# A change to a kernel

A Trainium2 kernel in raw Bass. Each change is traced through the code before it is run; then its result is given, and at the end why.

## The inputs

From the reference program:

~~~python
D_MODEL = 1024
BATCH = 1
SEQ = 256
DEPTH = 2
HEAD_DIM = 64
N_HEADS_A = 4
N_HEADS_B = 4
N_HEADS_C = 4
N_HEADS_D = 4
N_KV_D = 2
DIFF_DIM = HEAD_DIM // 2
IDX_HEADS = 8
IDX_DIM = 64
TOPK_MAX = 256
WINDOW = 128
BLOCK = 128
D_FF = 4 * D_MODEL
D_PLE = 256
ROPE_THETA = 10000.0
EPS = 1e-6
NEG_INF = -1e30
MIX_WIDTH = (N_HEADS_A + N_HEADS_B + N_HEADS_C + N_HEADS_D) * HEAD_DIM
SPLIT_WIDTHS = (
    N_HEADS_A * HEAD_DIM, N_HEADS_A * HEAD_DIM, N_HEADS_A * HEAD_DIM,
    IDX_HEADS * IDX_DIM, IDX_DIM, IDX_HEADS,
    N_HEADS_B * HEAD_DIM, N_HEADS_B * HEAD_DIM, N_HEADS_B * HEAD_DIM,
    N_HEADS_B,
    N_HEADS_C * HEAD_DIM, N_HEADS_C * HEAD_DIM, N_HEADS_C * HEAD_DIM,
    N_HEADS_D * HEAD_DIM, N_KV_D * HEAD_DIM, N_KV_D * HEAD_DIM,
)
D_IN = sum(SPLIT_WIDTHS)
ATTN_GROUPS = ((128, 1), (512, 4), (2048, 16))
N_GROUPS = len(ATTN_GROUPS)
HEADS_PER_GROUP = 6
N_ATTN_HEADS = N_GROUPS * HEADS_PER_GROUP
ATTN_WIDTH = N_ATTN_HEADS * HEAD_DIM
def setup_inputs(seed=0):
    out = dict(first_inputs(seed))
    for name, value in second_inputs(seed + 1).items():
        if name != "x":
            out[name + "_2"] = value
    return out
def setup_inputs(seed=0):
    import zlib
    import numpy as np
    out = dict(_drawn_inputs(seed))
    spreads = {}
    factors = {'lambda_q2': 5.467,
     'diff_subln': 2.851,
     'norm_pre_mlp': 2.765,
     'norm_post_mlp': 2.983,
     'rel_bias_2': 8.0,
     'b_in_2': 8.0,
     'sinks': 4.735}
    for name, (base, spread) in spreads.items():
        noise = np.random.default_rng([zlib.crc32(name.encode()), seed]).standard_normal(out[name].shape)
        drawn = base * np.exp(spread * noise) if base else spread * noise
        out[name] = __import__('jax').numpy.asarray(drawn.astype(out[name].dtype))
    for name, factor in factors.items():
        out[name] = (out[name] * factor).astype(out[name].dtype)
    return out
~~~

## The kernel

This version passes the check below. Parts that the changes do not touch are left out, as marked.

~~~python
import math
from contextlib import ExitStack
import numpy as np
import concourse.bass as bass
from concourse import mybir
F32 = mybir.dt.float32
F32R = mybir.dt.float32r
BF16 = mybir.dt.bfloat16
I32 = mybir.dt.int32
ALU = mybir.AluOpType
ACT = mybir.ActivationFunctionType
AX = mybir.AxisListType
P = 128
DM = 1024
S = 256
TILES = S // P
DEPTH = 2
KB = DM // P
COLS = 512
UK = 4
UNIT = UK * COLS
RAW = 4
PARTS = 2
HD = 64
EPS = 1e-6
LN_EPS = 1e-5
NEG = -1e30
# ... lines 28 to 30 left out
A_Q, A_K, A_V, A_IQ, A_IK, A_IW = 0, 256, 512, 768, 1280, 1344
B_Q, B_K, B_V, B_F = 1352, 1608, 1864, 2120
C_Q, C_K, C_V = 2124, 2380, 2636
D_Q, D_K, D_V = 2892, 3148, 3276
D_IN = 3404
# ... lines 36 to 41 left out
ATTN_W = 1152
HG = 6
GROUPS = ((128, 1), (512, 4), (2048, 16))
RQ0 = 3 * ATTN_W
SEG1 = 7
LAST2 = RQ0 - 6 * COLS
IN2 = 11648
RH, RDV = 4, 512
YA_W = 384
# ... lines 51 to 53 left out
V_RET, V_GATE, V_AP, V_RP, V_OUT, V_FFN, UNITS2 = 14, 30, 46, 48, 56, 60, 104
T_QK, T_JOB, T_MIX, T_N2, T_P, T_MLP, T_PX, TS1 = 4, 11, 30, 34, 38, 40, 56, 60
T2_QK, T2_JOB, T2_YA, T2_RET, T2_YB, T2_M, T2_FX, T2_FFN, TS2 = 4, 13, 31, 34, 42, 50, 54, 58, 80
# ... lines 57 to 70 stand in the diff
    if t <= T2_QK:
        return t
    return t - (T2_YA - T2_QK) - (0 if t <= T2_RET else T2_YB - T2_RET)
class Tally:
    def __init__(self, sem, per, credit=0, step=1):
        self.sem, self.per, self.credit, self.step = sem, per, credit, step
    def at(self, blk, layer, k):
        base = self.credit + (DEPTH * self.per[0] if blk else 0)
        return layer * (self.per[blk] * self.step) + (k + base) * self.step
def constants():
    i = np.arange(P)
    c = {}
    ident = np.eye(P, dtype=np.float32)
    tri = (np.arange(S)[:, None] <= np.arange(S)[None, :]).astype(np.float32)
# ... lines 85 to 91 stand in the diff
                             np.where(i[None] > i[:, None], 0.0, NEG)], 1).astype(np.float32)
# ... lines 93 to 100 left out
    c["c_rot"] = np.ascontiguousarray(np.stack([tile_rows(np.cos(ang)), tile_rows(np.sin(ang))], 1)).astype(np.float32)
# ... lines 102 to 109 left out
    ok = np.concatenate([np.tile((dist >= 0) & (d <= w) & (d % s == 0), (HG, 1)) for w, s in GROUPS])
    c["c_onehot"] = onehot
    c["c_ok"] = np.stack([ok.astype(np.float32), np.where(ok, 0.0, NEG).astype(np.float32)], 1)
    lam0 = np.array([0.8 - 0.6 * math.exp(-0.3 * n) for n in range(DEPTH)])
# ... lines 114 to 120 stand in the diff
        def psum(name, shape):
            return ctx.enter_context(nc.psum_tensor(name, shape, F32))
        def sem(name):
            return ctx.enter_context(nc.semaphore(name))
# ... lines 125 to 128 left out
        XH = sb("XH", [P, KB, S], F32R)
        XL = sb("XL", [P, KB, S], F32R)
        MH = sb("MH", [P, UK, S], F32R)
        ML = sb("ML", [P, UK, S], F32R)
        YH = sb("YH", [P, KB, S], F32R)
        YL = sb("YL", [P, KB, S], F32R)
        gains = sb("gains", [P, 2, DM])
        arena = sb("arena", [P, 17100])
        def room(lo, *dims):
            n = int(np.prod(dims))
            ap = arena[:, lo:lo + n]
            if len(dims) == 1:
                return ap
            names = "abcd"[:len(dims)]
            kw = {names[i]: dims[i] for i in range(1, len(dims))}
            return ap.rearrange(f"p ({' '.join(names)}) -> p {' '.join(names)}", **kw)
        Z = room(0, TILES, D_IN)
        DUP = room(6808, TILES, 384)
        QT = room(7576, 21, S)
        PR = room(12952, 2, 4, S)
        PT = room(15000, 2, TILES, 512)
# ... lines 150 to 156 left out
        TMP = room(2048, TILES, COLS)
# ... lines 158 to 173 stand in the diff
        TMP2 = room(12288, TILES, COLS)
        H2 = room(0, TILES, 256)
        swap = sb("swap", [P, 2, COLS])
        BIN = swap[:]
# ... lines 178 to 188 stand in the diff
        freq = sb("freq", [P, 96])
# ... lines 190 to 199 left out
        mx, nm, ls = (sb(n, [P, 12, 4]) for n in ("mx", "nm", "ls"))
        rl, es, ds_ = (sb(n, [P, 12, 4]) for n in ("rl", "es", "ds_"))
# ... lines 202 to 207 left out
        G = psum("G", [P, 4, 512])
        T = psum("T", [P, 2, 512])
        A = psum("A", [P, 2, 512])
# ... lines 211 to 214 left out
        s_used = Tally(sem("s_used"), (UNITS1, UNITS2), credit=PARTS)
        s_half = Tally(sem("s_half"), (2, 2))
        s_evac = Tally(sem("s_evac"), (CH1, 29), credit=2)
        s_t = Tally(sem("s_t"), (TS1, TS2))
        s_thi = Tally(sem("s_thi"), (TS1 - 26, TS2 - 35))
        s_tfree = Tally(sem("s_tfree"), (TS1, TS2), credit=2)
        s_x = Tally(sem("s_x"), (3, 2), credit=1)
# ... lines 222 to 237 left out
        s_log = Tally(sem("s_log"), (len(JOBS1), len(JOBS2)))
        s_nm = Tally(sem("s_nm"), (len(JOBS1), len(JOBS2)))
        s_exp = Tally(sem("s_exp"), (len(JOBS1), len(JOBS2)), credit=2)
        s_pv = Tally(sem("s_pv"), (len(JOBS1), len(JOBS2)))
        s_o = Tally(sem("s_o"), (len(JOBS1), len(JOBS2)), credit=2)
# ... lines 243 to 245 left out
        s_gain = Tally(sem("s_gain"), (2, 4), step=16)
        s_p = Tally(sem("s_p"), (1, 0), step=16)
        s_pp = Tally(sem("s_pp"), (2, 0), credit=2)
# ... lines 249 to 255 stand in the diff
        s_ro = Tally(sem("s_ro"), (0, RH))
# ... lines 257 to 263 left out
        s_const3 = sem("s_const3")
# ... lines 265 to 268 left out
        s_sin = sem("s_sin")
# ... lines 270 to 279 stand in the diff
                sp.wait_ge(s_lo.sem, s_lo.at(blk, L, u - RAW + 1))
                dst = raw[:, slot, 0:kb * cols].rearrange("p (k n) -> p k n", n=cols)
                return sp.dma_start(dst, src).then_inc(s_raw[slot].sem, 16)
# ... lines 283 to 285 left out
            def const(dst, src, sem_=s_const):
                sp.dma_start(dst, src).then_inc(sem_, 16)
# ... lines 288 to 335 left out
            with sp.Fori(0, DEPTH) as L:
# ... lines 337 to 349 left out
                    w_in_chunks(i, 0, 0, 0)
# ... lines 351 to 376 stand in the diff
# ... lines 377 to 419 left out
        def size(blk, c):
# ... lines 421 to 424 left out
            if c in (V_AP, V_AP + 1):
# ... lines 426 to 434 stand in the diff
# ... lines 435 to 445 left out
        def pair(n):
            return A[:, :, :] if n == 2 else G[:, 2 * n:2 * n + 2, :]
        @block.tensor
        def _(pe):
# ... lines 450 to 467 left out
            def bank_pair(n, cols=COLS):
                return lambda m: pair(n)[:, m, 0:cols]
            def chunk(blk, L, i, c, group, cols=COLS, hx=XH, lx=XL):
                for k in range(2):
                    unit(blk, L, i, c + k, hx, lx, UK * k, UK, cols, bank_pair(group, cols), k == 0, k == 1)
            def transposes(blk, L, i, t, blocks):
                pe.wait_ge(s_tfree.sem, s_tfree.at(blk, L, 2 * i + t - 1))
                for n, src in enumerate(blocks):
                    tr = nc.tensor.transpose(T[:, t % 2, n * P:(n + 1) * P], src, ident[:])
                tr.then_inc(s_t.sem, 1)
            def both(src, blocks):
                return [src[:, m, b * P:(b + 1) * P] for b in blocks for m in range(TILES)]
            def first_chunk(blk, L, c, t, xh, x, group=0):
                for k, (ready, n) in enumerate(((s_xh, xh), (s_x, x))):
                    pe.wait_ge(ready.sem, ready.at(blk, L, n))
                    turn(blk, L, 0, t + 2 * k, X[:, :, k * COLS:(k + 1) * COLS], UK)
                for k in range(2):
                    pe.wait_ge(s_tfree.sem, s_tfree.at(blk, L, t + 2 + 2 * k))
                    unit(blk, L, 0, c + k, XH, XL, UK * k, UK, COLS, bank_pair(group), k == 0, k == 1)
            def second_chunk(blk, L, c, between):
                unit(blk, L, 0, c, XH, XL, 0, UK, COLS, bank_pair(0), True, False)
                between()
                unit(blk, L, 0, c + 1, XH, XL, UK, UK, COLS, bank_pair(0), False, True)
            def turn(blk, L, i, t, src, nblocks, per=2):
                for b in range(0, nblocks, per):
                    transposes(blk, L, i, t + b // per, both(src, range(b, min(b + per, nblocks))))
            def job_outputs(blk, L, q, jobs, t0):
                kind, m, x = jobs[q]
                pe.wait_ge(s_tfree.sem, s_tfree.at(blk, L, t0 + job_end(jobs, q)))
# ... lines 497 to 521 stand in the diff
            pe.wait_ge(s_xin, 64)
            pe.wait_ge(s_bvec, 1)
            def logits1(L, q):
                kind, m, x = JOBS1[q]
# ... lines 526 to 529 left out
                if kind in "CD":
# ... lines 531 to 537 stand in the diff
                    dst = logit(q, u)
                    if kind == "C":
                        qb, kb = 13 + u // 2, 15 + u // 2
                        part = slice(32 * (2 * x + u % 2), 32 * (2 * x + u % 2) + 32)
# ... lines 542 to 555 left out
# ... lines 556 to 574 stand in the diff
                    if beside:
                        beside(q, False)
                    if q < len(jobs):
                        logits(L, q)
                    if beside:
                        beside(q, True)
                    if 1 <= q <= len(jobs):
                        job_turn(blk, L, q - 1, jobs, t0, probs)
                    if q >= 2:
                        job_outputs(blk, L, q - 2, jobs, t0)
# ... lines 585 to 680 left out
            with pe.Fori(0, DEPTH) as L:
                def w_in_chunk(i, c, u):
                    pe.wait_ge(s_evac.sem, s_evac.at(1, L, 2 * i + c - 1))
                    chunk(1, L, i, u, c % 2)
                first_chunk(1, L, 0, 0, 0, 0)
                with pe.Fori(0, 2) as i:
                    for c in range(1, 3):
# ... lines 688 to 703 stand in the diff
                            o = A[:, h % 2, 0:S] if kt == 0 else A[:, h % 2, S:S + P]
                            mm = nc.tensor.matmul(o, QTR[:, 8 + 2 * h + b, kt * P:(kt + 1) * P],
                                                  QTR[:, 2 * h + b, kt * P:S], start=b == 0, stop=b == 1)
                    mm.then_inc(s_sc.sem, 1)
                def outputs(h):
                    v = lambda kt: VR[:, kt, h * RDV:(h + 1) * RDV]
# ... lines 710 to 723 stand in the diff
# ... lines 724 to 782 left out
        def _(act):
            def act_(out_, in_, func, **kw):
                return nc.scalar.activation(out_, in_, func, **kw)
            def hi(blk, L, i, c):
                n, slot = size(blk, c), c % RAW
                act.wait_ge(s_raw[slot].sem, landed(blk, L, i, c))
                act.wait_ge(s_used.sem, s_used.at(blk, L, 4 * i + c - 1))
                act_(whi[:, c % PARTS, 0:n], raw[:, slot, 0:n], ACT.Copy).then_inc(s_hi.sem, 1)
            def his(blk, L, i, *cs):
                for c in cs:
                    hi(blk, L, i, c)
# ... lines 794 to 805 left out
            def turn_copy(blk, L, t, n, dst):
                for b in range(0, n, 2):
# ... lines 808 to 810 left out
                    act_(dst[:, b:b + k, :], T[:, tt % 2, 0:k * S].rearrange("p (k s) -> p k s", s=S),
                         ACT.Copy).then_inc(s_tfree.sem, 1)
            def root(blk, L, k, norm, n):
                act.wait_ge(s_ms.sem, s_ms.at(blk, L, k))
                act_(stat[:, 1, norm, 0:n], stat[:, 0, norm, 0:n], ACT.Sqrt).then_inc(s_sd.sem, 1)
            def exps(blk, L, q, jobs, probs):
# ... lines 817 to 840 stand in the diff
                const(subln, a["diff_subln"].rearrange("l n -> (l n)").partition_broadcast(P))
            act.sem_inc(s_exp.sem, s_exp.credit)
            act.wait_ge(s_tab, 1)
            act_(lsum, lsum, ACT.Exp).then_inc(s_le, 1)
# ... lines 845 to 847 left out
# ... lines 848 to 856 stand in the diff
                hi(0, L, 0, 0)
                turn_hi(0, L, 0, 2, UK, XH[:, UK:KB], gain=prec[:, 0, UK:KB])
                hi(0, L, 0, 1)
                act.wait_ge(s_x.sem, s_x.at(0, L, 0))
# ... lines 861 to 864 left out
                def project(i, c, cols=COLS):
                    act.wait_ge(s_used.sem, s_used.at(0, L, 4 * i + 2 * c + 2))
                    for m in range(TILES):
                        dst = Z[:, m, c * COLS:c * COLS + cols] if isinstance(i, int) else \
                            Z[:, m, bass.ds(i * 1024 + c * COLS, cols)]
                        src = pair(2 if c == CH1 - 1 else c % 2)[:, m, 0:cols]
                        ins = act_(dst, src, ACT.Copy, scale=stat[:, 2, 0, m:m + 1])
                    ins.then_inc(s_evac.sem, 1)
# ... lines 873 to 934 left out
                def inner(i, j, used, bank=0):
                    act.wait_ge(s_used.sem, s_used.at(0, L, 4 * i + used))
                    for m in range(TILES):
                        ins = act_(H[:, m, :], pair(bank)[:, m, :], ACT.Relu, scale=stat[:, 2, 3, m:m + 1])
# ... lines 939 to 945 stand in the diff
# ... lines 946 to 969 left out
            with act.Fori(0, DEPTH) as L:
# ... lines 971 to 974 left out
# ... lines 975 to 988 stand in the diff
                    act.wait_ge(s_evac.sem, s_evac.at(1, L, c + 1))
                    act_(dst, src, func).then_inc(s_sz.sem, 1)
# ... lines 991 to 1031 left out
                root(1, L, 6, 3, 2)
# ... lines 1033 to 1039 stand in the diff
                tt(lamv[:, n * 128:n * 128 + 64], lamv[:, n * 128:n * 128 + 64], lamv[:, n * 128 + 64:n * 128 + 128], ALU.mult)
            pool.drain()
            half = 16
# ... lines 1043 to 1068 left out
            with pool.Fori(0, DEPTH) as L:
# ... lines 1070 to 1077 left out
                ts(cur[:, 8:12], cur[:, 4:8], 1.0 / SCALE["D"], None, ALU.mult).then_inc(s_cur.sem, 1)
# ... lines 1079 to 1089 left out
                pool.wait_ge(s_evac.sem, s_evac.at(0, L, CH1))
                rope(pool, nc.gpsimd, RTP, D_K, 2, HD, 0)
                pool.drain()
                for kv in range(2):
                    for r in range(2):
# ... lines 1095 to 1100 stand in the diff
            def lo(blk, L, i, c):
                n, slot = size(blk, c), c % RAW
                dve.wait_ge(s_hi.sem, s_hi.at(blk, L, 4 * i + c + 1))
                tt(wlo[:, c % PARTS, 0:n], raw[:, slot, 0:n], whi[:, c % PARTS, 0:n].bitcast(F32),
                   ALU.subtract).then_inc(s_lo.sem, 1)
            def los(blk, L, i, *cs):
                for c in cs:
                    lo(blk, L, i, c)
# ... lines 1109 to 1129 left out
            def prep(blk, L, q, jobs):
# ... lines 1131 to 1141 stand in the diff
                if kind == "D":
# ... lines 1143 to 1145 left out
                if kind == "D":
# ... lines 1147 to 1155 stand in the diff
                    nc.vector.tensor_copy(dst[:, q % 2, kt, 0:w], T[:, t % 2, 0:w]).then_inc(s_tfree.sem, 1)
# ... lines 1157 to 1168 stand in the diff
                nc.vector.reciprocal(rl[:, q, :], ls[:, q, :])
                dve.drain()
                src = A[:, q % 2, 0:4 * HD].rearrange("p (u d) -> p u d", d=HD)
# ... lines 1172 to 1184 left out
            def run_jobs(blk, L, jobs, t0, dst, beside=None):
                for q in range(len(jobs) + 2):
                    if q < len(jobs):
                        prep(blk, L, q, jobs)
                    if 1 <= q <= len(jobs):
                        copy_turned(blk, L, q - 1, jobs, t0, dst)
                    if q >= 2:
                        outputs(blk, L, q - 2, jobs)
                    if beside:
                        beside(q)
# ... lines 1195 to 1211 left out
                stt(out=sind[:], in0=turns, scalar=-c, in1=sind[:], op0=ALU.mult, op1=ALU.add)
# ... lines 1213 to 1230 stand in the diff
            dve.drain()
            dve.sem_inc(s_xh.sem, 1)
            dve.sem_inc(s_x.sem, 1)
# ... lines 1234 to 1246 left out
            with dve.Fori(0, DEPTH) as L:
# ... lines 1248 to 1252 left out
                invert(0, L, 1, 0, 2).then_inc(s_rs.sem, 1)
# ... lines 1254 to 1260 stand in the diff
                for r in range(2):
# ... lines 1262 to 1306 left out
                    ts(LF[:, 4], LF[:, 3], -1.0 / SCALE["B"], None, ALU.mult).then_inc(s_lf.sem, 1)
# ... lines 1308 to 1318 left out
                def beside(q):
                    if q == 0:
                        lo(0, L, 0, 13)
                    elif q == 3:
                        dve.wait_ge(s_evac.sem, s_evac.at(0, L, CH1))
                        rope(dve, nc.vector, RT, D_Q, 4, HD, 0).then_inc(s_rope.sem, 1)
                    if q in (0, 1, 4, 5):
                        pick(1, TOPK // 4)
                    if q == 5:
                        mask(1)
                    elif q in (6, 7):
                        lo(0, L, 0, 8 + q)
# ... lines 1331 to 1405 left out
            with dve.Fori(0, DEPTH) as L:
                turn_lo(1, L, 0, 0, KB, XH, XL)
                los(1, L, 0, 0, 1)
# ... lines 1409 to 1433 stand in the diff
                    cos, sin = (rot[:, n].unsqueeze(2).to_broadcast([P, TILES, 2, P]) for n in range(2))
                    u = RTR[:]
                    tt(u[:, 0], x2, sin, ALU.mult)
                    tt(u[:, 1], x1, sin, ALU.mult)
                    dve.drain()
                    tt(x1, x1, cos, ALU.mult)
                    tt(x2, x2, cos, ALU.mult)
                    dve.drain()
# ... lines 1442 to 1459 stand in the diff
                        decayed(2 * (c - 12) + 1)
# ... lines 1461 to 1586 left out
~~~

## The check

Each version is built for the chip and then run in the instruction-level simulator with its race detector on. The run must end, and the outputs must be finite and agree with the reference within bounds. A version can fail by a data race, a semaphore race, a deadlock, NaN or inf, wrong values, a read of memory that it has not written, or a refusal by the build. The simulator fills memory that was never written with NaN and refuses most reads of bytes that still belong to an earlier tile.

## Change 1, to the kernel above

~~~diff
--- before.py
+++ after.py
@@ -57,14 +57,17 @@
 JOBS1 = [("B", 0, 0), ("A", 0, 0), ("B", 1, 0), ("C", 0, 0), ("C", 1, 0), ("C", 0, 1), ("C", 1, 1),
          ("A", 1, 0), ("D", 0, 0), ("D", 1, 0)]
 Q_TURN_C, Q_TURN_D = 1, 5
-JOBS2 = [("E", m, h) for h in range(HG) for m in range(TILES)]
+JOBS2 = [("E", m, pair) for pair in range(HG // 2) for m in range(TILES)]
+ATT_UNITS = 8
 MIXCOL = {"A": 0, "B": 256, "C": 512, "D": 768}
 SCALE = {"A": HD ** -0.5, "B": HD ** -0.5, "C": (HD // 2) ** -0.5, "D": HD ** -0.5, "E": HD ** -0.5}
 def job_banks(jobs, q):
-    between = 2 * (q >= Q_TURN_C) + 2 * (q >= Q_TURN_D) if jobs is JOBS1 else 0
+    if jobs is JOBS2:
+        return sum(2 * (m + 1) for _, m, _ in jobs[:q])
+    between = 2 * (q >= Q_TURN_C) + 2 * (q >= Q_TURN_D)
     return sum(m + 1 for _, m, _ in jobs[:q]) + between
 def job_end(jobs, q):
-    return job_banks(jobs, q) + jobs[q][1] + 1
+    return job_banks(jobs, q) + (2 if jobs is JOBS2 else 1) * (jobs[q][1] + 1)
 def split_no(blk, t):
     if blk == 0:
         return t if t <= T_QK else t - (T_MIX - T_QK)
@@ -85,7 +88,6 @@
     causal = np.where(np.arange(S)[None, :] <= np.arange(S)[:, None], 0.0, NEG).astype(np.float32)
     tile_rows = lambda a: np.ascontiguousarray(a.reshape(TILES, P, -1).transpose(1, 0, 2))
     c["c_ident"] = ident
-    c["c_flip"] = np.ascontiguousarray(ident[::-1])
     c["c_tri"] = tile_rows(tri)
     c["c_causal"] = tile_rows(causal)
     c["c_masks"] = np.stack([np.where(i[None] <= i[:, None], 0.0, NEG),
@@ -114,7 +116,7 @@
     c["c_lam"] = np.concatenate([lam0, 1.0 - lam0]).astype(np.float32)
     return c
 def program(nc, a, out):
-    bias_rows = nc.dram_tensor("bias_rows", (2, 18, 512), F32R, kind="Internal").ap()
+    bias_rows = nc.dram_tensor("bias_rows", (18, P, 512), F32, kind="Internal").ap()
     with ExitStack() as ctx:
         def sb(name, shape, dt=F32):
             return ctx.enter_context(nc.sbuf_tensor(name, shape, dt))
@@ -158,16 +160,18 @@
         PP = room(4096, TILES, DM)
         SG = room(8192, TILES, COLS)
         PB = room(14400, TILES, D_PLE)
-        Z2 = room(0, TILES, RQ0)
+        ZQK = room(0, TILES, 2 * ATTN_W)
+        ZV = room(4608, TILES, ATTN_W)
         QT2 = room(6912, 18, S)
-        PR2 = room(11520, 2, 3, S)
-        PT2 = room(13056, 2, TILES, 384)
+        PR2 = room(11520, 2, 3, P), room(12288, 2, 3, S)
+        PT2 = room(13824, 2, 1, 384), room(14592, 2, TILES, 384)
+        YA = room(16128, TILES, YA_W)
         BR = YH, YL
         QK = room(0, TILES, 2048)
         VR = room(4096, TILES, 2048)
         QTR = room(8192, 16, S)
         SCT = room(12288, RH, 384)
-        RTR = room(13056, 2, TILES, 2, P)
+        RTR = gains[:].rearrange("p a b -> p (a b)")[:, 0:1024].rearrange("p (a m h d) -> p a m h d", a=2, m=TILES, h=2)
         GZ = room(8192, TILES, COLS)
         SZ = room(9216, TILES, COLS)
         M = room(10240, TILES, DM)
@@ -178,11 +182,12 @@
         tri = swap[:, 0].rearrange("p (m s) -> p m s", m=TILES)
         causal = swap[:, 1].rearrange("p (m s) -> p m s", m=TILES)
         ident = sb("ident", [P, P])
-        flip = sb("flip", [P, P], F32R)
         identb = sb("identb", [P, P], BF16)
         maskb = sb("maskb", [P, 2, P], BF16)
         amask = sb("amask", [P, TILES, S], BF16)
         decay = sb("decay", [P, RH, 2, P])
+        rowsb = decay[0:18].rearrange("p a b c -> p (a b c)")[:, 0:512]
+        rowsb_of = lambda g: decay[HG * g:HG * g + HG].rearrange("p a b c -> p (a b c)")[:, 0:512]
         rot = sb("rot", [P, 2, TILES, P])
         cosd = sb("cosd", [P, TILES, 96])
         sind = sb("sind", [P, TILES, 96])
@@ -249,7 +254,7 @@
         s_sg = Tally(sem("s_sg"), (4, 0))
         s_sgf = Tally(sem("s_sgf"), (2, 0), credit=1)
         s_bin = [Tally(sem(f"s_bin{n}"), (0, n0), step=16) for n, n0 in ((0, 12), (1, 11))]
-        s_br = [Tally(sem(f"s_br{n}"), (0, 6), step=32) for n in (0, 1)]
+        s_br = [Tally(sem(f"s_br{n}"), (0, 2 - n), step=16) for n in (0, 1)]
         s_rot = Tally(sem("s_rot"), (0, 4))
         s_sc = Tally(sem("s_sc"), (0, RH))
         s_sd2 = Tally(sem("s_sd2"), (0, RH))
@@ -270,10 +275,13 @@
         s_bmm = sem("s_bmm")
         s_bvec = sem("s_bvec")
         s_brow = sem("s_brow")
+        s_dec = sem("s_dec")
+        s_seen = sem("s_seen")
+        s_tile = sem("s_tile")
         s_le = sem("s_le")
         s_out = sem("s_out")
         block = ctx.enter_context(nc.Block())
-        N_CONST, N_CONST2 = 7, 5
+        N_CONST, N_CONST2 = 7, 4
         @block.sync
         def _(sp):
             def unit(blk, L, u, src, kb, cols, slot):
@@ -351,26 +359,16 @@
                 for k in range(2):
                     unit(1, L, 12 + k, rows(w, L, 512 * k, UK, 6 * COLS, LAST2), UK, LAST2, k)
                 bias_in(6, 6 * COLS, LAST2, 0)
-                sp.wait_ge(s_x.sem, s_x.at(1, L, 0))
-                for n, name in enumerate(("ln1_g_2", "ln1_b_2")):
-                    sp.dma_start(gains[:, n:n + 1, :], a[name][bass.ds(L, 1), :].partition_broadcast(P)).then_inc(
-                        s_gain.sem, 16)
                 w_in_chunks(0, V_RET, 7, RQ0, 1)
-                sp.wait_ge(s_brow, 32)
-                sp.wait_ge(s_t.sem, s_t.at(1, L, T2_QK))
-                for q, (_, m, h) in enumerate(JOBS2):
-                    if q >= 2:
-                        sp.wait_ge(s_log.sem, s_log.at(1, L, q - 1))
-                    n = (m + 1) * P
-                    for part in range(2):
-                        src = bass.AP(bias_rows.tensor, (18 * part + h) * 512 + (1 - m) * P,
-                                      [[1, P], [HG * 512, 3], [1, n]]).bitcast(F32)
-                        sp.dma_start(BR[part][:, 3 * (q % 2):3 * (q % 2) + 3, 0:n].bitcast(F32), src).then_inc(s_br[q % 2].sem, 16)
                 with sp.Fori(0, 3) as i:
                     w_in_chunks(i, V_RET + 2, 8, RQ0 + COLS)
                 w_in_chunks(0, V_RET + 14, 14, RQ0 + 7 * COLS, 1)
                 with sp.Fori(0, 4) as i:
                     w_in_chunks(i, V_GATE, 15, RQ0 + 8 * COLS)
+                sp.wait_ge(s_rot.sem, s_rot.at(1, L, 4))
+                for n, name in enumerate(("ln1_g_2", "ln1_b_2")):
+                    sp.dma_start(gains[:, n:n + 1, :], a[name][bass.ds(L, 1), :].partition_broadcast(P)).then_inc(
+                        s_gain.sem, 16)
                 for n in range(2):
                     unit(1, L, V_AP + n, rows(a["w_attn_proj_2"], L, 0, 3, n * COLS, COLS), 3, COLS, (V_AP + n) % RAW)
                 for n in range(8):
@@ -426,9 +424,13 @@
                 return 3 * COLS
             small_unit = c >= UNITS2 - 2 or (c >= V_FFN + 4 and c % RAW < 2)
             return 2 * COLS if small_unit else UNIT
-        def logit_set(q):
-            g = G[:, 2 * (q % 2):2 * (q % 2) + 2, :]
-            return g.rearrange("p b (u s) -> p (b u) s", s=S)
+        def logit_set(q, x):
+            m = JOBS2[q][1]
+            g = G[:, 1 + x, 0:3 * P] if m == 0 else \
+                G[:, 1:4, :].rearrange("p b s -> p (b s)")[:, 3 * S * x:3 * S * (x + 1)]
+            return g.rearrange("p (g s) -> p g s", g=3)
+        def heads_out(q):
+            return G[:, 0, (q % 2) * P:(q % 2 + 1) * P]
         def logit(q, u):
             return G[:, 2 * (q % 2) + u % 2, u // 2 * S:(u // 2 + 1) * S]
         def rope(eng, engine, scratch, col, heads, d, tab):
@@ -497,25 +499,35 @@
                 if jobs is JOBS1 and q == 0:
                     pe.wait_ge(s_evac.sem, s_evac.at(0, L, CH1))
                 pe.wait_ge(s_o.sem, s_o.at(blk, L, q - 1))
-                for u in range(3 if kind == "E" else 4):
+                if kind == "E":
+                    for h in range(2):
+                        for g in range(3):
+                            for kt in range(m + 1):
+                                mm = nc.tensor.matmul(heads_out(q)[:, h * HD:(h + 1) * HD],
+                                                      PT2[m][:, h, kt, g * P:(g + 1) * P],
+                                                      ZV[:, kt, (g * HG + 2 * x + h) * HD:][:, 0:HD],
+                                                      start=g == 0 and kt == 0, stop=g == 2 and kt == m)
+                    mm.then_inc(s_pv.sem, 1)
+                    return
+                for u in range(4):
                     for kt in range(m + 1):
-                        if kind == "E":
-                            v = Z2[:, kt, 2 * ATTN_W + (u * HG + x) * HD:][:, 0:HD]
-                            mm = nc.tensor.matmul(A[:, q % 2, 0:HD], PT2[:, q % 2, kt, u * P:(u + 1) * P], v,
-                                                  start=(u == 0 and kt == 0), stop=(u == 2 and kt == m))
-                        else:
-                            col = {"A": A_V + u * HD, "B": B_V + u * HD, "D": D_V + u // 2 * HD,
-                                   "C": C_V + (2 * (u // 2) + x) * HD}[kind]
-                            mm = nc.tensor.matmul(A[:, q % 2, u * HD:(u + 1) * HD], PT[:, q % 2, kt, u * P:(u + 1) * P],
-                                                  Z[:, kt, col:col + HD], start=kt == 0, stop=kt == m)
+                        col = {"A": A_V + u * HD, "B": B_V + u * HD, "D": D_V + u // 2 * HD,
+                               "C": C_V + (2 * (u // 2) + x) * HD}[kind]
+                        mm = nc.tensor.matmul(A[:, q % 2, u * HD:(u + 1) * HD], PT[:, q % 2, kt, u * P:(u + 1) * P],
+                                              Z[:, kt, col:col + HD], start=kt == 0, stop=kt == m)
                 mm.then_inc(s_pv.sem, 1)
             def job_turn(blk, L, q, jobs, t0, probs):
                 kind, m, _ = jobs[q]
                 pe.wait_ge(s_exp.sem, s_exp.at(blk, L, q + 1))
                 for kt in range(m + 1):
                     t = t0 + job_banks(jobs, q) + kt
-                    transposes(blk, L, 0, t, [probs[:, q % 2, u, kt * P:(kt + 1) * P]
-                                              for u in range(3 if kind == "E" else 4)])
+                    transposes(blk, L, 0, t, [probs[:, q % 2, u, kt * P:(kt + 1) * P] for u in range(4)])
+            def pair_turn(L, q, kt):
+                m = JOBS2[q][1]
+                pe.wait_ge(s_exp.sem, s_exp.at(1, L, q + 1))
+                for h in range(2):
+                    t = T2_JOB + job_banks(JOBS2, q) + 2 * kt + h
+                    transposes(1, L, 0, t, [PR2[m][:, h, g, kt * P:(kt + 1) * P] for g in range(3)])
             pe.wait_ge(s_bconst, 48)
             nc.tensor.matmul(T[0:18, 0, :], arena[0:32, 256:274], arena[0:32, 512:1024], start=True, stop=True).then_inc(s_bmm, 1)
             pe.sem_inc(s_used.sem, s_used.credit)
@@ -531,7 +543,7 @@
                     q0 = Q_TURN_C if kind == "C" else Q_TURN_D
                     pe.wait_ge(s_tfree.sem, s_tfree.at(0, L, T_JOB + job_banks(JOBS1, q0)))
                 if kind == "B":
-                    pe.wait_ge(s_const3, 64)
+                    pe.wait_ge(s_const3, 48)
                     pe.wait_ge(s_lf.sem, s_lf.at(0, L, 3))
                 pe.wait_ge(s_exp.sem, s_exp.at(0, L, q - 1))
                 for u in range(4):
@@ -556,19 +568,15 @@
                     mm = nc.tensor.matmul(dst[:, m * P:n], identb[:], maskb[:, 0], start=False, stop=True)
                 mm.then_inc(s_log.sem, 1)
             def logits2(L, q):
-                _, m, h = JOBS2[q]
+                _, m, j = JOBS2[q]
                 n = (m + 1) * P
-                part = slice(HD * (h % 2), HD * (h % 2) + HD)
-                pe.wait_ge(s_exp.sem, s_exp.at(1, L, q - 1))
-                pe.wait_ge(s_br[q % 2].sem, s_br[q % 2].at(1, L, q // 2 + 1))
-                dst = logit_set(q)
+                pe.wait_ge(s_nm.sem, s_nm.at(1, L, q))
                 for g in range(3):
-                    b = 3 * g + h // 2
-                    nc.tensor.matmul(dst[:, g, 0:n], QT2[part, b, m * P:(m + 1) * P], QT2[part, 9 + b, 0:n],
-                                     start=True, stop=False)
-                    for b_part in range(2):
-                        mm = nc.tensor.matmul(dst[:, g, 0:n], flip[:], BR[b_part][:, 3 * (q % 2) + g, 0:n],
-                                              start=False, stop=b_part == 1)
+                    for h in range(2):
+                        part = slice(HD * h, HD * (h + 1))
+                        b = 3 * g + j
+                        mm = nc.tensor.matmul(logit_set(q, h)[:, g, :], QT2[part, b, m * P:(m + 1) * P],
+                                              QT2[part, 9 + b, 0:n], start=True, stop=True)
                 mm.then_inc(s_log.sem, 1)
             def run_jobs(blk, L, jobs, t0, logits, probs, beside=None):
                 for q in range(len(jobs) + 2):
@@ -688,16 +696,28 @@
                         w_in_chunk(i, c, 2 * c)
                 w_in_chunk(0, 5, 10)
                 pe.wait_ge(s_evac.sem, s_evac.at(1, L, 5))
-                turn(1, L, 0, T2_QK, Z2, 18)
-                chunk(1, L, 0, 12, 2, LAST2)
-                def v_there(q, logits_made):
-                    if q == 2 and logits_made:
-                        pe.wait_ge(s_evac.sem, s_evac.at(1, L, SEG1))
-                pe.wait_ge(s_tfree.sem, s_tfree.at(1, L, T2_JOB))
-                pe.wait_ge(s_evac.sem, s_evac.at(1, L, 6))
-                run_jobs(1, L, JOBS2, T2_JOB, logits2, PR2, v_there)
-                pe.wait_ge(s_o.sem, s_o.at(1, L, len(JOBS2)))
-                turn(1, L, 0, T2_YA, Z2, 3, per=1)
+                turn(1, L, 0, T2_QK, ZQK, 18)
+                chunk(1, L, 0, 12, 0, LAST2)
+                def ret_unit(u):
+                    if u == 0:
+                        pe.wait_ge(s_tfree.sem, s_tfree.at(1, L, T2_JOB))
+                    elif u % 2 == 0:
+                        pe.wait_ge(s_evac.sem, s_evac.at(1, L, SEG1 + u // 2))
+                    unit(1, L, 0, V_RET + u, XH, XL, UK * (u % 2), UK, COLS, bank_pair(2), u % 2 == 0, u % 2 == 1)
+                ret_unit(0)
+                pe.wait_ge(s_evac.sem, s_evac.at(1, L, SEG1))
+                for q in range(len(JOBS2) + 2):
+                    turned = 1 <= q <= len(JOBS2)
+                    if turned:
+                        pair_turn(L, q - 1, 0)
+                    if q < len(JOBS2):
+                        logits2(L, q)
+                    if turned and JOBS2[q - 1][1]:
+                        pair_turn(L, q - 1, 1)
+                    if q >= 2:
+                        job_outputs(1, L, q - 2, JOBS2, T2_JOB)
+                    if q + 1 < ATT_UNITS:
+                        ret_unit(q + 1)
                 def scores(h):
                     for kt in range(TILES):
                         for b in range(2):
@@ -710,14 +730,14 @@
                     nc.tensor.matmul(A[:, 0], SCT[:, h, 0:P], v(0), start=True, stop=True)
                     nc.tensor.matmul(A[:, 1], SCT[:, h, P:S], v(0), start=True, stop=False)
                     nc.tensor.matmul(A[:, 1], SCT[:, h, S:S + P], v(1), start=False, stop=True).then_inc(s_ro.sem, 1)
-                with pe.Fori(0, 2) as i:
-                    for c in range(2):
-                        w_in_chunk(i, SEG1 + c, V_RET + 2 * c)
                 w_in_chunk(0, 11, V_RET + 8)
+                pe.wait_ge(s_o.sem, s_o.at(1, L, len(JOBS2)))
+                turn(1, L, 0, T2_YA, YA, 3, per=1)
                 pe.wait_ge(s_rot.sem, s_rot.at(1, L, 4))
                 turn(1, L, 0, T2_RET, QK, 16)
                 w_in_chunk(0, 12, V_RET + 10)
                 pe.wait_ge(s_tfree.sem, s_tfree.at(1, L, T2_YB))
+                pe.wait_ge(s_evac.sem, s_evac.at(1, L, 11))
                 scores(0)
                 scores(1)
                 w_in_chunk(0, 13, V_RET + 12)
@@ -817,24 +837,32 @@
                 kind, m, _ = jobs[q]
                 n = (m + 1) * P
                 act.wait_ge(s_nm.sem, s_nm.at(blk, L, q + 1))
-                src = logit_set(q)
-                if kind == "E":
-                    act_(probs[:, q % 2, :, 0:n], src[:, 0:3, 0:n], ACT.Exp, bias=nm[:, q, 0:1], scale=SCALE[kind],
-                         accum_out=ls[:, q, 0:1]).then_inc(s_exp.sem, 1)
-                    return
                 if kind == "D":
                     act_(es[:, q, :], ds_[:, q, :], ACT.Exp)
                 for u in range(4):
                     ins = act_(probs[:, q % 2, u, 0:n], logit(q, u)[:, 0:n], ACT.Exp, bias=nm[:, q, u:u + 1],
                                scale=SCALE[kind], accum_out=ls[:, q, u:u + 1])
                 ins.then_inc(s_exp.sem, 1)
+            def pair_exps(L, q):
+                m = JOBS2[q][1]
+                act.wait_ge(s_nm.sem, s_nm.at(1, L, q + 1))
+                for h in range(2):
+                    ins = act_(PR2[m][:, h], PR2[m][:, h], ACT.Exp, bias=nm[:, q, h:h + 1], scale=SCALE["E"],
+                               accum_out=ls[:, q, h:h + 1])
+                ins.then_inc(s_exp.sem, 1)
+            def pair_copies(L, q):
+                m = JOBS2[q][1]
+                for kt in range(m + 1):
+                    for h in range(2):
+                        t = T2_JOB + job_banks(JOBS2, q) + 2 * kt + h
+                        act.wait_ge(s_t.sem, s_t.at(1, L, t + 1))
+                        act_(PT2[m][:, h, kt], T[:, t % 2, 0:384], ACT.Copy).then_inc(s_tfree.sem, 1)
             def const(dst, src, sem_=s_const2):
                 act.dma_start(dst, src).then_inc(sem_, 16)
             with nc.allow_non_contiguous_dma(reason="small parameters"):
                 const(arena[0:32, 256:274], a["rel_bias_2"], s_bconst)
                 const(arena[0:32, 512:1024], a["c_onehot"], s_bconst)
                 const(arena[0:18, 1024:2048].rearrange("p (a b) -> p a b", a=2), a["c_ok"], s_bconst)
-                const(arena[:, 2560:2688], a["c_flip"])
                 const(room(0, 2, P), a["c_masks"])
                 const(bforget, a["b_forget"].rearrange("l n -> (l n)").partition_broadcast(P))
                 const(sink, a["sinks"].rearrange("l n -> (l n)").partition_broadcast(P))
@@ -848,9 +876,8 @@
             act_(sind[:], sind[:], ACT.Sin).then_inc(s_sin, 1)
             act.wait_ge(s_xin, 64)
             act.wait_ge(s_bvec, 1)
-            for n in range(2):
-                act.dma_start(bias_rows[n].bitcast(F32), BR[n][0:18, 0:2, :].rearrange("p k s -> p (k s)").bitcast(
-                    F32)).then_inc(s_brow, 16)
+            for g in range(3):
+                act.dma_start(bias_rows[g::3], rowsb_of(g).unsqueeze(1).to_broadcast([HG, P, 512])).then_inc(s_brow, 16)
             with act.Fori(0, DEPTH) as L:
                 act.wait_ge(s_cur.sem, s_cur.at(0, L, 1))
                 turn_hi(0, L, 0, 0, UK, XH, gain=prec[:, 0])
@@ -939,7 +966,6 @@
                     ins.then_inc(s_act.sem, 1)
                 hi(0, L, 0, U_MLP + 2)
                 inner(0, 0, U_MLP + 2, 2)
-                act.wait_ge(s_brow, 32)
                 turn_hi(0, L, 0, T_P, 2, YH, per=1)
                 hi(0, L, 0, U_MLP + 3)
                 turn_hi(0, L, 0, T_MLP, UK, MH)
@@ -975,14 +1001,15 @@
                 his(1, L, 0, 10, 11, 12)
                 turn_copy(1, L, T2_QK, 18, QT2)
                 hi(1, L, 0, 13)
-                for q in range(len(JOBS2)):
-                    exps(1, L, q, JOBS2, PR2)
-                    if q in (2, 4):
-                        hi(1, L, 0, 13 + q // 2)
+                his(1, L, 0, V_RET, V_RET + 1)
+                for q in range(len(JOBS2) + 2):
+                    if 1 <= q <= len(JOBS2):
+                        pair_copies(L, q - 1)
+                    hi(1, L, 0, V_RET + 2 + q)
+                    if q < len(JOBS2):
+                        pair_exps(L, q)
+                hi(1, L, 0, V_RET + 10)
                 turn_hi(1, L, 0, T2_YA, 3, MH, per=1)
-                with act.Fori(0, 2) as i:
-                    his(1, L, i, V_RET + 2, V_RET + 3, V_RET + 4, V_RET + 5)
-                hi(1, L, 0, V_RET + 10)
                 turn_copy(1, L, T2_RET, 16, QTR)
                 his(1, L, 0, *range(V_RET + 11, V_GATE + 2))
                 def gate(c, func, dst, src):
@@ -1033,7 +1060,7 @@
         @block.gpsimd
         def _(pool):
             tt, ts = nc.gpsimd.tensor_tensor, nc.gpsimd.tensor_scalar
-            for dst, src in ((tri, "c_tri"), (causal, "c_causal"), (decay[:], "c_decay"), (rot[:], "c_rot")):
+            for dst, src in ((tri, "c_tri"), (causal, "c_causal"), (rot[:], "c_rot")):
                 pool.dma_start(dst, a[src]).then_inc(s_const3, 16)
             pool.wait_ge(s_const, 16 * N_CONST)
             for n in range(2):
@@ -1095,6 +1122,17 @@
                         ins = nc.gpsimd.tensor_copy(DUP[:, :, P + (2 * kv + r) * HD:P + (2 * kv + r + 1) * HD],
                                                     Z[:, :, D_K + kv * HD:D_K + (kv + 1) * HD])
                 ins.then_inc(s_prope.sem, 1)
+            pool.wait_ge(s_brow, 48)
+            pool.dma_start(decay[:], a["c_decay"]).then_inc(s_dec, 16)
+            with pool.Fori(0, DEPTH) as L:
+                def bias_tiles(j, free):
+                    pool.wait_ge(*free)
+                    pool.sem_inc(s_tile, 1)
+                    src = bass.AP(bias_rows.tensor, 6 * j * P * 512 + P - 1, [[511, P], [P * 512, 6], [1, S]])
+                    pool.dma_start(BR[j % 2][:, 0:6, :].bitcast(F32), src).then_inc(s_br[j % 2].sem, 16)
+                bias_tiles(0, (s_t.sem, s_t.at(1, L, T2_QK)))
+                bias_tiles(1, (s_t.sem, s_t.at(1, L, T2_QK)))
+                bias_tiles(2, (s_nm.sem, s_nm.at(1, L, 2)))
         @block.vector
         def _(dve):
             tt, ts, stt = nc.vector.tensor_tensor, nc.vector.tensor_scalar, nc.vector.scalar_tensor_tensor
@@ -1131,11 +1169,6 @@
                 kind, m, _ = jobs[q]
                 n = (m + 1) * P
                 dve.wait_ge(s_log.sem, s_log.at(blk, L, q + 1))
-                if kind == "E":
-                    nc.vector.tensor_reduce(mx[:, q, 0:1], logit_set(q)[:, 0:3, 0:n], AX.XY, ALU.max)
-                    dve.drain()
-                    ts(nm[:, q, 0:1], mx[:, q, 0:1], -SCALE[kind], None, ALU.mult).then_inc(s_nm.sem, 1)
-                    return
                 g = G[:, 2 * (q % 2):2 * (q % 2) + 2, :].rearrange("p b (h s) -> p h b s", s=S)
                 nc.vector.tensor_reduce(mx[:, q, :].rearrange("p (h b) -> p h b", b=2), g[:, :, :, 0:n], AX.X, ALU.max)
                 dve.drain()
@@ -1147,9 +1180,29 @@
                     dve.drain()
                     ins = tt(ds_[:, q, :], cur[:, 4:8], nm[:, q, :], ALU.add)
                 ins.then_inc(s_nm.sem, 1)
+            def pair_prep(L, q):
+                _, m, j = JOBS2[q]
+                if m == 0:
+                    dve.wait_ge(s_br[j % 2].sem, s_br[j % 2].at(1, L, j // 2 + 1))
+                dve.wait_ge(s_log.sem, s_log.at(1, L, q + 1))
+                dve.sem_inc(s_seen, 1)
+                for h in range(2):
+                    bias = BR[j % 2][:, 3 * h:3 * h + 3, P * (1 - m):S].bitcast(F32)
+                    nc.vector.tensor_tensor_reduce(PR2[m][:, h], logit_set(q, h), bias, 1.0, 2 * NEG, ALU.add, ALU.max,
+                                                   mx[:, q, h:h + 1])
+                dve.drain()
+                ts(nm[:, q, 0:2], mx[:, q, 0:2], -SCALE["E"], None, ALU.mult).then_inc(s_nm.sem, 1)
+            def pair_outputs(L, q):
+                _, m, j = JOBS2[q]
+                dve.wait_ge(s_pv.sem, s_pv.at(1, L, q + 1))
+                nc.vector.reciprocal(rl[:, q, 0:2], ls[:, q, 0:2])
+                dve.drain()
+                tt(YA[:, m, 2 * j * HD:2 * (j + 1) * HD].rearrange("p (h d) -> p h d", h=2),
+                   heads_out(q).rearrange("p (h d) -> p h d", h=2),
+                   rl[:, q, 0:2].unsqueeze(2).to_broadcast([P, 2, HD]), ALU.mult).then_inc(s_o.sem, 1)
             def copy_turned(blk, L, q, jobs, t0, dst):
                 kind, m, _ = jobs[q]
-                w = (3 if kind == "E" else 4) * P
+                w = 4 * P
                 for kt in range(m + 1):
                     t = t0 + job_banks(jobs, q) + kt
                     dve.wait_ge(s_t.sem, s_t.at(blk, L, t + 1))
@@ -1157,12 +1210,6 @@
             def outputs(blk, L, q, jobs):
                 kind, m, x = jobs[q]
                 dve.wait_ge(s_pv.sem, s_pv.at(blk, L, q + 1))
-                if kind == "E":
-                    nc.vector.reciprocal(rl[:, q, 0:1], ls[:, q, 0:1])
-                    dve.drain()
-                    ts(Z2[:, m, x * HD:(x + 1) * HD], A[:, q % 2, 0:HD], rl[:, q, 0:1], None,
-                       ALU.mult).then_inc(s_o.sem, 1)
-                    return
                 if kind == "D":
                     tt(ls[:, q, :], ls[:, q, :], es[:, q, :], ALU.add)
                     dve.drain()
@@ -1213,18 +1260,11 @@
             dve.drain()
             ts(sind[:], sind[:], 3.1415925, -3.1415925, ALU.min, ALU.max).then_inc(s_ang, 1)
             dve.wait_ge(s_const2, 16 * N_CONST2)
-            nc.vector.tensor_copy(flip[:], arena[:, 2560:2688])
             ok = arena[0:18, 1024:2048].rearrange("p (a b) -> p a b", a=2)
-            rowsb = arena[0:18, 2048:2560]
             dve.wait_ge(s_bmm, 1)
             tt(rowsb, T[0:18, 0, :], ok[:, 0], ALU.mult)
             dve.drain()
-            tt(rowsb, rowsb, ok[:, 1], ALU.add)
-            dve.drain()
-            parts = [b[0:18, 0:2, :].rearrange("p k s -> p (k s)") for b in BR]
-            nc.vector.tensor_copy(parts[0], rowsb)
-            dve.drain()
-            tt(parts[1], rowsb, parts[0].bitcast(F32), ALU.subtract).then_inc(s_bvec, 1)
+            tt(rowsb, rowsb, ok[:, 1], ALU.add).then_inc(s_bvec, 1)
             nc.vector.tensor_copy(maskb[:], room(0, 2, P))
             dve.wait_ge(s_xin, 64)
             nc.vector.tensor_copy(identb[:], ident[:])
@@ -1254,7 +1294,7 @@
                 los(0, L, 0, *range(2, 8))
                 dve.wait_ge(s_evac.sem, s_evac.at(0, L, 3))
                 dve.wait_ge(s_rot0, 1)
-                dve.wait_ge(s_const3, 64)
+                dve.wait_ge(s_const3, 48)
                 rope(dve, nc.vector, RT, A_IQ, 9, HD, 0)
                 ts(IW[:], Z[:, :, A_IW:A_IW + IDX_HEADS], IDX_HEADS ** -0.5 * HD ** -0.5, None, ALU.mult)
                 dve.drain()
@@ -1409,25 +1449,23 @@
                 def project(i, c, dst, cols=COLS):
                     dve.wait_ge(s_used.sem, s_used.at(1, L, 4 * i + 2 * c + 2))
                     dve.wait_ge(s_bin[c % 2].sem, s_bin[c % 2].at(1, L, i + c // 2 + 1))
-                    bank = 2 if c == SEG1 - 1 else c % 2
+                    bank = 2 if SEG1 <= c < SEG1 + ATT_UNITS // 2 else c % 2
                     tt(dst, pair(bank)[:, :, 0:cols], BIN[:, c % 2, 0:cols].unsqueeze(1).to_broadcast([P, TILES, cols]),
                        ALU.add).then_inc(s_evac.sem, 1)
                 with dve.Fori(0, 2) as i:
                     for c in range(2):
                         los(1, L, i, 2 * c + 2, 2 * c + 3)
-                        project(i, c, Z2[:, :, bass.ds(i * 1024 + c * COLS, COLS)])
+                        project(i, c, ZQK[:, :, bass.ds(i * 1024 + c * COLS, COLS)])
                 los(1, L, 0, 10, 11)
-                project(0, 4, Z2[:, :, 4 * COLS:5 * COLS])
+                dve.wait_ge(s_used.sem, s_used.at(1, L, 10))
+                dve.wait_ge(s_bin[0].sem, s_bin[0].at(1, L, 3))
+                half = BIN[:, 0, :].unsqueeze(1).to_broadcast([P, TILES, COLS])
+                tt(ZQK[:, :, 2048:2304], pair(0)[:, :, 0:256], half[:, :, 0:256], ALU.add)
+                tt(ZV[:, :, 0:256], pair(0)[:, :, 256:512], half[:, :, 256:512], ALU.add).then_inc(s_evac.sem, 1)
                 lo(1, L, 0, 12)
-                project(0, 5, Z2[:, :, 5 * COLS:6 * COLS])
+                project(0, 5, ZV[:, :, 256:768])
                 lo(1, L, 0, 13)
-                def beside(q):
-                    if q == 1:
-                        project(0, 6, Z2[:, :, 6 * COLS:6 * COLS + LAST2], LAST2)
-                    elif q in (3, 5):
-                        lo(1, L, 0, 14 + q // 5)
-                run_jobs(1, L, JOBS2, T2_JOB, PT2, beside)
-                turn_lo(1, L, 0, T2_YA, 3, MH, ML, per=1)
+                project(0, 6, ZV[:, :, 768:1152], LAST2)
                 def rotate(i, c):
                     x = QK[:, :, bass.ds(i * 1024 + c * COLS, COLS)].rearrange("p m (h e d) -> p m h e d", e=2, d=P)
                     x1, x2 = x[:, :, :, 0], x[:, :, :, 1]
@@ -1442,18 +1480,30 @@
                     tt(x1, x1, u[:, 0], ALU.subtract)
                     ins = tt(x2, x2, u[:, 1], ALU.add)
                     return ins
-                with dve.Fori(0, 2) as i:
-                    for c in range(2):
-                        los(1, L, i, V_RET + 2 + 2 * c, V_RET + 3 + 2 * c)
-                        project(i, SEG1 + c, QK[:, :, bass.ds(i * 1024 + c * COLS, COLS)])
+                los(1, L, 0, V_RET, V_RET + 1)
+                dve.wait_ge(s_dec, 16)
+                for q in range(len(JOBS2) + 2):
+                    c = q // 2
+                    if q % 2:
+                        project(0, SEG1 + c, QK[:, :, c * COLS:(c + 1) * COLS])
+                    if q < len(JOBS2):
+                        pair_prep(L, q)
+                    lo(1, L, 0, V_RET + 2 + q)
+                    if q >= 2:
+                        pair_outputs(L, q - 2)
+                    if q % 2:
                         dve.drain()
-                        rotate(i, c).then_inc(s_rot.sem, 1)
+                        rotate(0, c).then_inc(s_rot.sem, 1)
+                lo(1, L, 0, V_RET + 10)
+                turn_lo(1, L, 0, T2_YA, 3, MH, ML, per=1)
+                lo(1, L, 0, V_RET + 11)
                 def decayed(h):
                     dve.wait_ge(s_sc.sem, s_sc.at(1, L, h + 1))
                     tt(SCT[:, h, 0:S], A[:, h % 2, 0:S], decay[:, h].rearrange("p a b -> p (a b)"), ALU.mult)
                     tt(SCT[:, h, S:S + P], A[:, h % 2, S:S + P], decay[:, h, 0], ALU.mult).then_inc(s_sd2.sem, 1)
                 for c in range(11, 15):
-                    los(1, L, 0, 2 * c + 2, 2 * c + 3)
+                    if c > 11:
+                        los(1, L, 0, 2 * c + 2, 2 * c + 3)
                     project(0, c, VR[:, :, (c - 11) * COLS:(c - 10) * COLS])
                     if c in (12, 13):
                         decayed(2 * (c - 12))
~~~

### Trace

1. Hunks in order.
 - JOBS2: 12 head jobs become 6 head-pair jobs; `job_banks`/`job_end` count two T slots per key tile.
 - `c_flip` goes. `bias_rows` becomes (18, P, 512) F32.
 - Arena: ZQK, ZV, PR2, PT2 and YA are placed; RTR moves into `gains`.
 - `flip` goes; `rowsb` borrows `decay`.
 - Semaphores: `s_br` recounted; `s_dec`, `s_seen`, `s_tile` new; N_CONST2 becomes 4.
 - Sync: bias loads removed, `gains` load later.
 - Logits use G banks 1 to 3; `heads_out` uses G bank 0.
 - PE: pair jobs interleaved with `ret_unit` in A.
 - ACT: in-place exps, PT2 copies, bias-row stores.
 - Pool: two constants plus rot, decay load, bias tiles.
 - DVE: `tensor_tensor_reduce`, outputs into YA, retention projection and rotation inside the job loop.

2. T counts. m=0 takes 2 slots and m=1 takes 4, so six jobs take 3*(2+4)=18. T2_JOB 13 + 18 = 31 = T2_YA. `pair_turn` and `pair_copies` both use `T2_JOB + job_banks + 2*kt + h`, in rising order. Closed.

3. Arena, in floats: ZQK 0–4608, ZV –6912, QT2 –11520, PR2 –12288 and –13824, PT2 –14592 and –16128, YA –16896, below 17100. During the jobs QK (0–4096) overwrites only ZQK. The first write is `project(0, SEG1 + c, ...)`, which waits for `s_used` of ret units 0 and 1; those follow `turn(..., ZQK, 18)` on PE. VR (4096–8192) overlays live ZV, but `project(0, 11, ...)` waits for units V_RET+8 and +9, issued after the last `job_outputs`. PE matmuls complete in program order, so this closes.

4. Constants. On ACT the printed `s_const2` loads are now masks, b_forget, sinks and subln: four, matching N_CONST2 = 4. Pool issues three `s_const3` loads, and both waits become 48. `s_bconst` keeps 48.

5. Bias rows. DVE writes `rowsb` on partitions 0–17, drains, adds and raises `s_bvec`. ACT waits for it and issues three DMAs, 16 each, into `bias_rows[g::3]`, so head h of group g is row 3h+g. Pool waits for 48 before replacing `decay`. DVE waits `s_dec` 16 before the later `decayed` calls. Reader and overwriter are both ordered.

6. Bias indexing. Offset 6*j*P*512 + 127 with partition step 511 reads copy p at column 127-p+s. The old flip gave (1-m)*128 + 127-p + s; slicing `P * (1 - m):S` gives the same. The largest position in a row block is 127+511*127+255 = 65279, below 65536, and the last row is 17. Row 3h+g agrees with `3 * h:3 * h + 3`. Values and bounds hold.

7. Bias buffers. Per layer `s_br[0]` gets 32 and `s_br[1]` 16, matching per-layer counts 2 and 1. j=0 waits 16, j=1 waits its own 16, j=2 waits 32. Tile 2 overwrites BR[0] after `s_nm` 2, when jobs 0 and 1, the only readers of j=0, are finished. Can the two outstanding loads fill each other's count? Tiles 0 and 1 use different semaphores, and tile 2 cannot be issued until tile 0 has been consumed. No.

8. Pair buffers. PR2[m] is shared by jobs q and q+2. `pair_prep(q+2)` waits for `s_log` of q+2; PE issues that in trip q+2, after `pair_turn(q)` in trip q+1. PT2[m] is rewritten after the transposes of q+2 in trip q+3, after `job_outputs(q)` in trip q+2. Exps in place wait for `s_nm`, raised after a drain. Closed.

9. Logits. At m=1, h=0 covers flat columns 0–768 of banks 1–3 and h=1 covers 768–1536; each 256-wide group stays in one bank. Rows 0–63 and 64–127 are different row tiles, which the Trainium skill's PSUM page forbids in one bank at once. Issue order gives banks 1,2,1,3,2,3: neighbours always differ. The return to bank 2 comes three matmuls later, with another matmul of each row tile between. At m=0 the banks alternate 1,2. No group accumulates, so bit clearing is harmless. `logits2(q)` waits for `s_nm` q, so the previous readers are done.

10. `tensor_tensor_reduce` takes one PSUM input and one SBUF input, legal for VectorE. Shapes are [P,3,128] or [P,3,256] on all operands. The start 2*NEG is finite and lies below the mask; `accum_out` lands in `mx` and a drain precedes its use. That the builder takes this call positionally rests on its signature, which is not printed.

11. PV. The six (or three) matmuls of h=0 finish before h=1 starts, so clearing the bank's bits loses nothing. ZV column `(g * HG + 2 * x + h) * HD` is the right head, and `ls` sums over all three groups, as the removed code did.

12. Do the two halves of `heads_out` collide? Both are in G bank 0. `job_outputs(q)` waits `s_o.at(q-1)`; with credit 2 that means outputs of jobs up to q-2. DVE may still be due to read job q-1 in the same bank. The bytes differ (128-column halves), so there is no overlap by address. The skill says a same-bank access by two engines in one cycle is an error. In time, between PV(q-1) and PV(q) PE issues the whole of `ret_unit(q+2)`, four k-blocks over two m-tiles at 512 columns, and for most q transposes and logits as well. DVE's read is a tiny reciprocal plus a 128-column multiply. For q=5, `ret_unit(7)` still stands between. The separation is by duration, not a semaphore; this stays open as a risk.

13. Deadlock, middle trip q=3. ACT `hi(V_RET+5)` needs `ret_unit(3)` used; PE issues that in trip 2. `ret_unit(3)` needs `lo(V_RET+3)`, from DVE trip 1. DVE `project(0, 8)` needs ret units 2 and 3, from PE trips 1 and 2. `ret_unit(4)` needs chunk 8 evacuated, at the start of DVE trip 3, and PE has by then supplied all that it needs. Trip 0: `ret_unit(0)` and `ret_unit(1)` need los done before the loop. Last trips: lo reaches V_RET+9, then +10 and +11 explicitly, with `if c > 11` skipping the duplicates. `lo(V_RET+11)` waits for ACT past `turn_copy(T2_RET)`, whose transposes need `s_rot` 4, already raised. No cycle appears.

14. Banks afterwards. Chunk 11 takes G banks 2–3 after the last prep (`s_exp` 6 implies it). Chunk 12 takes banks 0–1 after `s_o` 6. `scores(0)` in A waits `s_evac` 11, covering chunk 10, the last in A. Closed by the added `pe.wait_ge(s_evac.sem, s_evac.at(1, L, 11))`.

15. `gains` as scratch. RTR needs 1024 of 2048 floats. The LN gains are loaded only after `s_rot` 4, the last rotation's increment. The previous users of `gains` are in left-out lines; the old load waited for `s_x`, which DVE work on the next layer follows through X. `s_seen` and `s_tile` have no printed waiter.

16. Weighing. Addresses, counts, shapes and semaphore chains close. The riskiest access is `heads_out`: same bank, different columns, separated by a whole `ret_unit`. A detector ordering by bank would reject it as a data race; one that goes by bytes or by overlap in time would not. The forecast is a pass, with that race as the main alternative.

Verdict before the run: it passes the check (chance of passing: 63 in 100).

### Result

The version failed with a data race.

~~~text
PsumBankConflict: PSUM bank conflict (core 0): PE WRITE(G) and the earlier PE WRITE(G) both use PSUM bank 2, partitions 0-31, and nothing orders them: the earlier instruction is PE instruction #3903 and engine PE is only synchronized with PE instructions through #3871. PSUM collision: two Tensor Engine matmuls from different row tiles (stationary operands at SBUF partitions 64 and 0, tiling mode 64x128) write the same PSUM bank quadrant (partitions 0-127 and 0-127) without ordering. The PE array runs different row tiles of one tiling mode concurrently; on trn2 this is NRT error 1004 (PSUM_COLLISION) at 4 or more fp32 columns per matmul and silently wrong sums at 1-2 columns.
Prior Instruction I-3172 :  PE Matmult out=[dt.float32@G_set+1280:[[2048, 128], [1, 256]]] in=[dt.float32@arena_set+1103616:[[17100, 64], [1, 256]], dt.float32@arena_set+1101440:[[17100, 64], [1, 128]]] start_tensor_calc=True stop_tensor_calc=True tile_size=(64, 128) tile_position=(64, 0) 
Current Instruction I-3175 :  PE Matmult out=[dt.float32@G_set+1024:[[2048, 128], [1, 256]]] in=[dt.float32@arena_set+10752:[[17100, 64], [1, 256]], dt.float32@arena_set+8576:[[17100, 64], [1, 128]]] start_tensor_calc=True stop_tensor_calc=True tile_size=(64, 128) tile_position=(0, 0) 
~~~

## Trying a fix

The earlier write (#3903, I-3172, row tile 64) starts at G_set+1280; the current I-3175, row tile 0, at 1024. In the new `logit_set` at m=1, head 1 with g=0 starts at 512+768=1280 and head 0 with g=2 at 512+512=1024: both bank 2. The new g-outer loop in `logits2` issues them without a wait; PE is synchronized only through #3871. Step 9 saw the return and trusted distance. The repair tried here is completion ordering: heads go in order with a PE wait at m=1. Step 12's risk is the same slip: `heads_out` puts both parities in bank 0, yet `job_outputs` allows job q-1's read to remain pending. Pair jobs must wait for it.

~~~diff
--- before.py
+++ after.py
@@ -258,4 +258,5 @@
         s_rot = Tally(sem("s_rot"), (0, 4))
         s_sc = Tally(sem("s_sc"), (0, RH))
+        s_rowtile = Tally(sem("s_rowtile"), (0, HG // 2))
         s_sd2 = Tally(sem("s_sd2"), (0, RH))
         s_ro = Tally(sem("s_ro"), (0, RH))
@@ -499,5 +500,5 @@
                 if jobs is JOBS1 and q == 0:
                     pe.wait_ge(s_evac.sem, s_evac.at(0, L, CH1))
-                pe.wait_ge(s_o.sem, s_o.at(blk, L, q - 1))
+                pe.wait_ge(s_o.sem, s_o.at(blk, L, q if kind == "E" else q - 1))
                 if kind == "E":
                     for h in range(2):
@@ -572,10 +573,14 @@
                 n = (m + 1) * P
                 pe.wait_ge(s_nm.sem, s_nm.at(1, L, q))
-                for g in range(3):
-                    for h in range(2):
-                        part = slice(HD * h, HD * (h + 1))
+                for h in range(2):
+                    if h and m:
+                        pe.wait_ge(s_rowtile.sem, s_rowtile.at(1, L, j + 1))
+                    part = slice(HD * h, HD * (h + 1))
+                    for g in range(3):
                         b = 3 * g + j
                         mm = nc.tensor.matmul(logit_set(q, h)[:, g, :], QT2[part, b, m * P:(m + 1) * P],
                                               QT2[part, 9 + b, 0:n], start=True, stop=True)
+                    if m and h == 0:
+                        mm.then_inc(s_rowtile.sem, 1)
                 mm.then_inc(s_log.sem, 1)
             def run_jobs(blk, L, jobs, t0, logits, probs, beside=None):
~~~

Head 0's last matmul raises `s_rowtile`, and head 1 starts only after it; three m=1 jobs per layer match `HG // 2`. PV of job q now follows output q-1, which DVE issues in trip q+1 and which needs only PE trips up to q+1, so no cycle appears. One more semaphore is used. Later stages, such as `gains` as scratch and the moved loads, have not yet been reached in block 1, so a hidden fault is the main risk. Chance of passing: 77 in 100.

The patched version failed with a semaphore race.

~~~text
SemaphoreRace: PE (I-3663) waits for semaphore $111 s_tfree >= 156, which can be met by DVE (I-8023) (incremented it to 156) and also by Activation (I-6220) (incremented it to 157): on hardware the wait may pass after either.
~~~

### A second try, on top of the first

The first fault is gone; another that it hid shows. In block 1, layer 0, `s_tfree.at(1, 0, k)` is 120+2+k, so 156 is k=34: T tile 35, the second of `turn(1, L, 0, T2_RET, QK, 16)`, needs tile 33 freed. DVE frees that last YA tile in `turn_lo(..., T2_YA, ...)`; Activation's `turn_copy(1, L, T2_RET, 16, QTR)` frees tile 34. Tile 34 waits only through tile 32, so its increment can stand in for DVE's. Formerly the rotations followed `turn_lo`, so `s_rot` 4 ordered both; the change moved them into the job loop, before it. PE must wait for all YA tiles before the RET turn, as at T2_JOB and T2_YB. The ACT-to-DVE change at T2_YA is covered by `job_end` 31.

~~~diff
--- before.py
+++ after.py
@@ -740,4 +740,5 @@
                 turn(1, L, 0, T2_YA, YA, 3, per=1)
                 pe.wait_ge(s_rot.sem, s_rot.at(1, L, 4))
+                pe.wait_ge(s_tfree.sem, s_tfree.at(1, L, T2_RET))
                 turn(1, L, 0, T2_RET, QK, 16)
                 w_in_chunk(0, 12, V_RET + 10)
~~~

Every Activation increment for RET tiles now follows a PE wait that counts all YA increments, so neither engine can stand in for the other. No cycle arises: DVE reaches `turn_lo` after `lo(V_RET+10)`, which needs only chunk 11, issued earlier on PE. No count or space changes. The attention jobs passed in this run's order; what remains is a hidden fault in the later retention and gain-loading lines, some of them left out. Chance of passing: 82 in 100.

The patched version passed the check.

The run confirms the wait before the RET turn together with the three hunks of the first patch; no hunk ran alone, so the `s_o` wait for pair jobs is reasoned, not proven. The body of `turn_lo` is left out; that it raises `s_tfree` for the YA tiles is read from the call and from the message, which names DVE. The 31 that the second try gives for `job_end` is `T2_JOB` 13 plus `job_end` 18. The patched version was not run on a chip. The patch cures the reported faults with real order. It gives up overlap: at m=1 head 1's matmuls into bank 3 also wait for head 0, and each PV waits for the previous job's output.

## Why change 1 failed

Two rules decide the case.

- The Trainium skill's PSUM page says that different row tiles may not access one bank at the same time, and that software must keep them apart. Before the change, a job of `logits2` had one head, so its 64-row matmuls all used one row tile; neighbouring jobs used different bank pairs, and the wait on `s_exp` came before a pair was used again.
- For a wait for a count where each increment is 1, as here, an increment that it did not count is safe only if it is ordered after the wait or after the increments counted. Activation's increment for T tile 34 was ordered after neither. Without the added wait, tile 35 could overwrite its T bank while DVE still read tile 33.

Chip harm from the bank conflict is unclear and was not run. The skill measures error 1004 for overlapping row tiles, but here one matmul on each row tile stands between the pair, and the skill also says matmuls start and complete in program order.

The trace in hindsight. Step 9 went wrong. It cited the rule and listed the banks correctly, then closed on "neighbours always differ" and "another matmul of each row tile between". That took distance in the stream for ordering.

Step 12 found a real gap and rightly left it open, since only duration separates the two accesses; no printed wait closes it. No run reported it, and the patched version closes it with the `s_o` wait for pair jobs.

The second fault lay between steps 2 and 13. Step 2 counted the T slots but not which engine frees each one. Step 13 noted that `s_rot` 4 was "already raised" before the RET turn and took that only as proof against a deadlock. An earlier raise also meant that it no longer stood for the end of `turn_lo` on the YA tiles.

Step 16 forecast a pass and named `heads_out` as the riskiest access; the access that failed first was the one that step 9 had accepted.

To carry over. When matmuls from different row tiles of one tiling mode share a PSUM tensor, compute the bank and the 32-partition quadrants of every output slice, and where two row tiles share both, require a wait or an explicit drain; other matmuls in between are neither for the checker. When work moves earlier, check what its semaphore used to order, above all where two engines raise one count.
